# A change to a kernel

A Trainium2 kernel in raw Bass. Each change is traced through the code before it is run; then its result is given, and at the end why.

## The inputs

From the reference program:

~~~python
D_MODEL = 1024
BATCH = 1
SEQ = 256
DEPTH = 1
N_META = 16
CHUNK = 128
META_PAD = (-N_META) % CHUNK
RET_HEADS = 8
RET_DK = 64
RET_DV = 128
RET_QK_W = RET_HEADS * RET_DK
RET_V_W = RET_HEADS * RET_DV
MLA_HEADS = 8
MLA_Q_RANK = 384
MLA_KV_RANK = 256
MLA_NOPE = 64
MLA_ROPE = 32
MLA_DV = 64
MLA_QK = MLA_NOPE + MLA_ROPE
D_FF = ((-(-8 * D_MODEL // 3) + 255) // 256) * 256
ROPE_BASE = 10000.0
RMS_EPS = 1e-6
GN_EPS = 1e-5
SPLIT_SIZES = (RET_QK_W, RET_QK_W, RET_V_W, RET_V_W, MLA_Q_RANK, MLA_KV_RANK, MLA_ROPE, D_MODEL, D_MODEL)
SPLIT_IDX = tuple(int(s) for s in np.cumsum(SPLIT_SIZES)[:-1])
D_IN = int(sum(SPLIT_SIZES))
DEPTH_2 = 2
N_EVEN = (DEPTH_2 + 1) // 2
N_ODD = DEPTH_2 // 2
MIX_W = D_MODEL
A_WIDTH = MIX_W // 2
A_GROUPS = 8
A_GDIM = A_WIDTH // A_GROUPS
B_WIDTH = MIX_W // 2
B_HEADS = 8
B_HDIM = B_WIDTH // B_HEADS
QBLOCK = 128
C_HEADS = 4
C_V = MIX_W // C_HEADS
C_QK = C_V // 2
C_CHUNK = 128
CONV_W = 4
D_FF_2 = 4 * D_MODEL
EPS = 1e-6
def setup_inputs(seed=0):
    out = dict(first_inputs(seed))
    for name, value in second_inputs(seed + 1).items():
        if name != "x":
            out[name + "_2"] = value
    return out
def setup_inputs(seed=0):
    import zlib
    import numpy as np
    out = dict(_drawn_inputs(seed))
    spreads = {}
    factors = {'norm_mix_w': 2.985,
     'ret_gn_w': 6.405,
     'mla_q_norm_w': 8.0,
     'mla_kv_norm_w': 8.0,
     'norm_ffn_w': 3.245,
     'sg_ln_g_2': 3.972,
     'sg_ln_b_2': 8.0,
     'sb_q_norm_g_2': 5.48,
     'sb_k_norm_g_2': 5.459,
     'od_conv_b_2': 8.0,
     'od_i_b_2': 64.0,
     'od_out_norm_g_2': 3.643}
    for name, (base, spread) in spreads.items():
        noise = np.random.default_rng([zlib.crc32(name.encode()), seed]).standard_normal(out[name].shape)
        drawn = base * np.exp(spread * noise) if base else spread * noise
        out[name] = jnp.asarray(drawn.astype(out[name].dtype))
    for name, factor in factors.items():
        out[name] = (out[name] * factor).astype(out[name].dtype)
    return out
~~~

## The kernel

This version passes the check below. Parts that the changes do not touch are left out, as marked.

~~~python
from contextlib import ExitStack
import concourse.bass as bass
from concourse import mybir
F32 = mybir.dt.float32
F32R = mybir.dt.float32r
ALU = mybir.AluOpType
ACT = mybir.ActivationFunctionType
AX_X = mybir.AxisListType.X
P = 128
D = 1024
KT = D // P
S = 256
META = 16
L = S + META
HEADS = 8
# ... lines 16 to 18 left out
WARM = 10
AHEAD = 3
# ... lines 21 to 34 stand in the diff
    LATE_COLS[_name] = (_at, _w)
    _at += _w
N_LATE = _at
PAR_COLS = {}
# ... lines 39 to 49 stand in the diff
        self.base, self.here, self.i, self.per = {}, {}, None, {}
    def value(self, name):
        v = self.base.get(name, 0) + self.here.get(name, 0)
        return v if self.i is None or not self.per.get(name) else self.i * self.per[name] + v
    def post(self, ins, name):
        ins.then_inc(self.sems[name], 1)
        self.here[name] = self.here.get(name, 0) + 1
        self.engine.wait_ge(self.sems[name], self.value(name))
    def run(self, ins):
        self.post(ins, self.step)
# ... lines 60 to 80 left out
def plan_chunks(w):
    chunks, index = [], {}
    def add(name, *parts):
        index[name] = len(chunks)
        chunks.append(parts)
# ... lines 86 to 125 left out
    for j in (2, 3, 0, 1):
        add(f"za{j}", cols(ev, 256 * j, 256))
# ... lines 128 to 132 left out
    add("gates", cols(od, 3072, 8))
# ... lines 134 to 140 left out
def build(nc, w, params, consts, late, ln_gb, out):
# ... lines 142 to 144 left out
    for n, parts in enumerate(chunks):
        total[n % RING] += 32 if n == in_halves else 16 * len(parts)
# ... lines 147 to 149 left out
    with ExitStack() as ctx:
        def sb(name, shape, dt=F32):
            return ctx.enter_context(nc.sbuf_tensor(name, shape, dt))
        sems = Sems(lambda name: ctx.enter_context(nc.semaphore(name)))
        raw = sb("raw", [P, RING, W_CHUNK])
        whi = sb("whi", [P, RING, W_CHUNK], F32R)
        wlo = sb("wlo", [P, RING, W_CHUNK], F32R)
        x_all = sb("x_all", [P, KT, L])
# ... lines 158 to 164 stand in the diff
        small = sb("small", [P, 72])
        reg = {k: sb(k, [P, n]) for k, n in REGION.items()}
        proj = ctx.enter_context(nc.psum_tensor("proj", [P, 4, 512], F32))
        aux = ctx.enter_context(nc.psum_tensor("aux", [P, 4, 512], F32))
        def C(name):
            a, n = CONST_COLS[name]
            return cst[:, a:a + n]
        def V(name, j=0):
            a, _ = PAR_COLS[name]
            return par[:, a + j:a + j + 1]
        late_at = CONST_COLS["rot_ret"][0]
        def LC(name):
            a, n = LATE_COLS[name]
            return cst[:, late_at + a:late_at + a + n]
        def f(name, a, *dims):
            n = 1
            for d in dims:
                n *= d
            ap = reg[name][:, a:a + n]
            if len(dims) == 1:
                return ap
            if len(dims) == 2:
                return ap.rearrange("p (a b) -> p a b", a=dims[0])
            return ap.rearrange("p (a b c) -> p a b c", a=dims[0], b=dims[1])
# ... lines 189 to 191 left out
        def turned(k):
            return proj[:, k - 2, 0:L] if k in (4, 5) else aux[:, k % 6, 0:L]
# ... lines 194 to 200 stand in the diff
        gat = small[:, 32:48]
        stat = small[:, 48:54]
        both_gains = small[:, 64:72]
        x_tok = f("f1", 0, 3, D)
        warm = f("f3", 0, P)
        sq = f("f2", 0, KT, L)
# ... lines 207 to 221 stand in the diff
        k_all = f("f2", 0, 8, L)
        v_feat = f("f1", 2048, 4, L)
        v_tok = f("f6", 0, 3, 512)
        prob = f("f1", 2048, 2, 2, L)
        pt = f("f6", 1536, 3, S)
# ... lines 227 to 236 stand in the diff
        M1 = dict(tag="m1", n=D_MLP // 256, kt=2, k0=D_FF // P + D_MLP // 256)
        loop_first = {d["tag"]: index[d["tag"] + "A0"] for d in (FFN, M0, M1)}
# ... lines 239 to 247 left out
        order = {n: j for j, n in enumerate(turns_of_banks)}
# ... lines 249 to 252 left out
        def _(sp):
            def load(n, i=None):
                if n >= RING:
                    sp.wait_ge(sems["lo_ready"], at(lambda m: m - RING + 1, n, i))
                off = 0
                for part in chunks[n]:
# ... lines 259 to 261 left out
                    for rows in ((0, P),) if n != in_halves else ((0, P // 2), (P // 2, P)):
                        rows = slice(*rows)
                        sp.dma_start(dst[rows], src(c)[rows]).then_inc(sems[f"raw_landed{n % RING}"], 16)
# ... lines 265 to 267 left out
            for half, x_sem, w_sem in ((0, "x_left", "first_left"), (1, "x_right", "raw_landed0")):
                c = slice(512 * half, 512 * half + 512)
                sp.dma_start(x_tok[0:META, 0, c], meta[:, c]).then_inc(sems[x_sem], 16)
                sp.dma_start(x_tok[META:P, 0, c], x[0:P - META, c]).then_inc(sems[x_sem], 16)
                sp.dma_start(x_tok[:, 1, c], x[P - META:2 * P - META, c]).then_inc(sems[x_sem], 16)
                sp.dma_start(x_tok[0:META, 2, c], x[S - META:S, c]).then_inc(sems[x_sem], 16)
                sp.dma_start(raw[:, 0, 1024 * half:1024 * half + 1024].rearrange("p (k n) -> p k n", k=4),
                             first[:, 4 * half:4 * half + 4]).then_inc(sems[w_sem], 16)
            load(1)
# ... lines 277 to 282 stand in the diff
                    load(n)
                turns = (d["n"] - 2) // 2
                with sp.Fori(0, turns) as i:
# ... lines 286 to 289 left out
            for d, tag in ((FFN, "ffn"), (M0, "m0"), (M1, "m1")):
# ... lines 291 to 293 left out
                if tag == "ffn":
                    sp.wait_ge(sems["q_mla_roped"], 1)
                    sp.dma_start(cst[:, late_at:late_at + N_LATE], late).then_inc(sems["late_in"], 16)
                stream(d)
                n += 2 * d["n"]
                if tag == "ffn":
                    sp.wait_ge(sems["merged"], 1)
                    sp.dma_start(f("f6", 0, 8, P), w["sg_w_2"][0].rearrange("g t s -> t g s")).then_inc(sems["sg_in"], 16)
                    sp.dma_start(f("f6", 1024, 2, 512), ln_gb).then_inc(sems["sg_in"], 16)
            for j in range(4):
                c, b = j // 2 * 512, j % 2
                sp.wait_ge(sems["out_ready"], j + 1)
                sp.dma_start(out[0, b * P:(b + 1) * P, c:c + 512], f("f4", 512 * j, 512)).then_inc(sems["stored"], 16)
            sp.wait_ge(sems["stored"], 64)
        @block.tensor
        def _(pe):
            mm = nc.tensor.matmul
            def split_mm(o, w_of, x_of, kt, first=True, last=True, skip=False, gate=None):
                ins = None
                for k in range(kt):
                    if gate:
                        gate(k)
                    for j, (a, b) in enumerate(((0, 0), (0, 1), (1, 0))):
                        ins = mm(o, w_of(a, k), x_of(b, k), start=first and k == 0 and j == 0,
# ... lines 318 to 339 left out
            def project(name, blocks=2, src=u, t0=0, t=L, kt=KT, width=256, m=P, step=P, off=0, gate=None, between=None):
                n = index[name]
                _, b = begin(n)
# ... lines 343 to 349 left out
            def project_tokens(name, width=256, gate=None):
                n = index[name]
                _, b = begin(n)
# ... lines 353 to 379 left out
            for k in range(KT):
# ... lines 381 to 384 left out
                for b, (t, m) in enumerate(KEY_BLOCKS):
                    ins = nc.tensor.transpose(turned(k)[:, t:t + m], x_tok[0:m, b, k * P:(k + 1) * P], C("ident")[0:m, 0:m])
                ins.then_inc(sems["x_turned"], 1)
            for j in range(WARM // 2):
                mm(proj[:, 0, 0:P], warm, warm, start=True, stop=True)
# ... lines 390 to 408 left out
            for j in range(2):
                ins = mm(aux[:, j, :], C("rot_ret"), preq[:, 2 * j:2 * j + 2, :], start=True, stop=True)
            ins.then_inc(sems["q_rotated"], 1)
            project("rk1")
            project("rv0")
            read_out("rk1")
            pe.wait_ge(sems["q_roped"], 1)
            for j in range(4):
                ins = mm(aux[:, j, 0:L], C("rot_ret"), prek[:, j, :], start=True, stop=True)
            ins.then_inc(sems["k_rotated"], 1)
            for j in range(1, 4):
# ... lines 420 to 435 stand in the diff
            finish(split_mm(proj[:, b + 1, 0:L], lambda a, k: W(a, n, 0, KT, 256)[:, k, P:2 * P], lambda a, k: u[:, a, k, :], KT))
            n2 = index["c2"]
            _, b = begin(n2)
# ... lines 439 to 470 stand in the diff
                    for j in range(3):
                        mm(proj[:, b, 0:S], C("ones"), low_sq[:, j * S:(j + 1) * S], start=j == 0, stop=j == 2)
# ... lines 473 to 482 stand in the diff
                for q in range(4):
                    ins = split_mm(proj[0:96, b + q // 2, (q % 2) * S:(q % 2 + 1) * S],
                                   lambda a, k: W(a, n, 0, 3, 384)[:, k, 96 * q:96 * q + 96],
                                   lambda a, k: v[:, a, k, :], 3)
                finish(ins)
# ... lines 488 to 497 stand in the diff
                    pe.wait_ge(sems["lo_ready"], n + 1)
# ... lines 499 to 514 left out
            pe.wait_ge(sems["gn_root"], 1)
            for j in range(4):
                ins = mm(aux[0:96, j, :], C("rot_mla")[0:96, :], q_pre[0:96, 2 * j:2 * j + 2, :], start=True, stop=True)
# ... lines 518 to 522 left out
            for h in range(HEADS):
                if h % 4 == 0:
                    pe.wait_ge(sems["q_sin"], h // 4 + 1)
                ins = mm(aux[:, h // 2, (h % 2) * S:(h % 2 + 1) * S], C("ident")[0:8, h:h + 1].to_broadcast([8, P]), rows8,
# ... lines 527 to 530 left out
            for b, (t, m) in enumerate(KEY_BLOCKS):
                for q in range(4):
                    ins = nc.tensor.transpose(aux[0:m, b, q * P:(q + 1) * P], v_feat[:, q, t:t + m], C("ident"))
# ... lines 534 to 550 left out
                        ins = nc.tensor.transpose(o, prob[:, h % 2, b, t:t + m], C("ident"))
                ins.then_inc(sems["prob_turned"], 1)
            def mla_values(h):
                pe.wait_ge(sems["pt_ready"], h + 1)
                p0 = 64 * (h % 2)
# ... lines 556 to 571 left out
            for c in range(2):
                n = index[f"mo{c}"]
                _, b = begin(n)
# ... lines 575 to 646 left out
                ins = nc.tensor.transpose(aux[:, 2 + g // 4, (g % 4) * P:(g % 4 + 1) * P], f("f6", 0, 8, P)[:, g, :], C("ident"))
# ... lines 648 to 664 left out
            sb_q, sb_k, sb_v = f("f3", 0, 4, S), f("f3", 1024, 4, S), f("f5", 0, 2, 512)
            def sb_scores(a):
                if a >= 2:
                    pe.wait_ge(sems["sb_attn"], a - 1)
                for e in range(2):
                    p0, z = 64 * e, sb_z(a)[:, e]
# ... lines 671 to 706 left out
            _, b = begin("mixed")
# ... lines 708 to 716 left out
            _, b = begin("ya_turn")
# ... lines 718 to 749 left out
                    ins = nc.tensor.transpose(aux[0:4, 1 + j, b * P:(b + 1) * P], gat[:, 8 * b + 4 * j:8 * b + 4 * j + 4], C("ident"))
            ins.then_inc(sems["gates_turned"], 1)
            project("qk1", t0=META, t=S)
            rows = f("f6", 1536, 3, S)
            pe.wait_ge(sems["rows_ready"], 1)
            for b in range(2):
                ins = nc.tensor.transpose(aux[:, 0, 4 * b:4 * b + 4], rows[0:4, 0, b * P:(b + 1) * P], C("ident")[0:4, 0:4])
# ... lines 757 to 770 left out
            def o_scores(h):
# ... lines 772 to 775 left out
                mm(bank[:, S:S + P], oqk[:, 4 + h, P:S], oqk[:, h, P:S], start=True, stop=True).then_inc(sems["o_scores"], 1)
# ... lines 777 to 823 left out
            for k in range(KT):
                if k % 2 == 0:
                    pe.wait_ge(sems["final_ready"], k // 2 + 1)
                for b in range(2):
                    bank = proj[:, 2 * b + k // 4, :]
                    ins = nc.tensor.transpose(bank[:, (k % 4) * P:(k % 4 + 1) * P], x2[:, k, b * P:(b + 1) * P], C("ident"))
# ... lines 830 to 832 left out
        def _(eng):
# ... lines 834 to 846 left out
            def root(src, dst, scale, eps_ap, name):
                A.post(act(dst, src, ACT.Sqrt, bias=eps_ap, scale=scale), name)
            def read_out(name):
                eng.wait_ge(sems["proj_free"], order[index.get(name, name)] + 1)
            nc.scalar.dma_start(cst[:, 0:2 * P], consts[:, 0:2 * P]).then_inc(sems["ident_in"], 16)
            nc.scalar.dma_start(par[:, :], params).then_inc(sems["par_in"], 16)
            eng.wait_ge(sems["small_ready"], 1)
            eng.wait_ge(sems["par_in"], 16)
            def scaled(k):
                eng.wait_ge(sems["x_turned"], k + 1)
                A.post(act(u[:, 0, k, :], turned(k), ACT.Copy, scale=V("norm_mix", k)), "u_hi")
# ... lines 858 to 862 left out
                scaled(k)
# ... lines 864 to 870 stand in the diff
                A.post(act(sq[:, 2 * c:2 * c + 2, :], x_all[:, 2 * c:2 * c + 2, :], ACT.Square), "sq_ready")
# ... lines 872 to 885 stand in the diff
                root(proj[:, b + 1, 0:L], r_all[:, 2, :], 1.0 / 256, eps, "root_ready")
                for j in range(3):
# ... lines 888 to 902 stand in the diff
                else:
                    read_out(name)
                    t = th_m[:, 2 * (h - 4):2 * (h - 4) + 2, :]
# ... lines 906 to 916 stand in the diff
            def soft(h):
                eng.wait_ge(sems["neg_max"], h + 1)
                for b in range(2):
                    ins = act(prob[:, h % 2, b, :], aux[:, b, 0:L], ACT.Exp, bias=nb[:, b:b + 1], scale=96.0 ** -0.5,
# ... lines 921 to 925 left out
            for h in range(HEADS):
                name = f"gr{h}" if h < 4 else f"ro{h - 4}"
                if h + 1 < HEADS:
                    soft(h + 1)
                pump(index[name])
                if h == 0:
                    eng.wait_ge(sems["chunk_used"], index["ukv"] + 1)
                    eng.wait_ge(sems["y_ret_val"], 1)
                    A.post(act(v[:, 0, :, :], rg, ACT.Copy, scale=0.5), "y_ret_hi")
                if h < 4:
                    read_out(name)
                    t = yr[:, 2 * h:2 * h + 2, :]
                    A.post(act(t, t, ACT.Tanh, scale=0.5), "gate_tanh")
# ... lines 939 to 945 left out
            for j in range(4):
                eng.wait_ge(sems["merged"], j + 1)
                A.post(act(v[:, 0, 2 * j:2 * j + 2, :], yr[:, 2 * j:2 * j + 2], ACT.Copy, scale=0.5), "merged_hi")
# ... lines 949 to 1127 left out
        def _(eng):
            G = Lane(eng, sems, "pool_step")
            gp = nc.gpsimd
            eng.wait_ge(sems["kr_roped"], 1)
# ... lines 1132 to 1134 left out
            G.post(gp.tensor_tensor(q_pre[0:96], q_pre[0:96], bc(C("cos_mla")[0:96, META:L], 8), ALU.mult), "q_cos")
        @block.vector
        def _(eng):
            ve = nc.vector
            B = Lane(eng, sems, "dve_step")
            done = [0]
            free = [0]
            def tt(o, a, b, op):
                return ve.tensor_tensor(o, a, b, op)
            def stt(o, a, s, b, op0, op1):
                return ve.scalar_tensor_tensor(out=o, in0=a, scalar=s, in1=b, op0=op0, op1=op1)
            def ts(o, a, s, op, s2=None, op2=None):
                return ve.tensor_scalar(o, a, s, s2, op) if op2 is None else ve.tensor_scalar(o, a, s, s2, op, op2)
# ... lines 1148 to 1169 left out
            B.post(ve.memset(warm, 0.0), "warm_ready")
            def keep(k):
                B.post(ve.tensor_copy(x_all[:, k, :], turned(k)), "x_ready")
            def first_lo(k):
                eng.wait_ge(sems["u_hi"], k + 1)
                ins = stt(u[:, 1, k, :], turned(k), V("norm_mix", k), hi32(u[:, 0, k, :]), ALU.mult, ALU.subtract)
# ... lines 1176 to 1179 left out
            def lo_pair(c, gain, norm_no, x=x2, t0=META):
                for k in (2 * c, 2 * c + 1):
                    eng.wait_ge(sems["u_hi"], 8 * norm_no + k + 1)
                    ins = stt(u[:, 1, k, t0:L], x[:, k, :], gain(k), hi32(u[:, 0, k, t0:L]), ALU.mult, ALU.subtract)
# ... lines 1184 to 1202 left out
            for k in range(4, KT):
                keep(k)
# ... lines 1205 to 1212 stand in the diff
            rq = r1[:, META:L]
            for c in range(2):
# ... lines 1215 to 1220 left out
            B.run(tt(q_ret, rot, bc(C("sin_ret")[:, META:L], 4), ALU.mult))
            B.run(tt(preq, preq, bc(C("cos_ret")[:, META:L], 4), ALU.mult))
# ... lines 1223 to 1228 stand in the diff
            B.run(tt(k_ret, aux[:, :, 0:L], bc(C("sin_ret"), 4), ALU.mult))
            B.run(tt(prek, prek, bc(C("cos_ret"), 4), ALU.mult))
            B.post(tt(k_ret, k_ret, prek, ALU.add), "k_roped")
            for c in range(1, 4):
# ... lines 1233 to 1243 stand in the diff
            b = arrive("c2")
            B.run(tt(ackv[:, 1, :], proj[:, b, 0:L], r1, ALU.mult))
# ... lines 1246 to 1252 stand in the diff
                eng.wait_ge(sems["root_ready"], 3)
                B.run(ve.reciprocal(r_all[:, 1, 0:S], r_all[:, 1, 0:S]))
                freed(ve.reciprocal(r_all[:, 2, :], r_all[:, 2, :]))
            def low_lo():
                for j in range(3):
                    eng.wait_ge(sems["low_hi"], j + 1)
                    B.run(stt(v[:, 1, j, :], acq[:, j, :], V("q_norm", j), hi32(v[:, 0, j, :]), ALU.mult, ALU.subtract))
                for j in range(2):
                    eng.wait_ge(sems["low_hi"], j + 4)
                    ins = stt(ckv_split(1, j), ackv[:, j, :], V("kv_norm", j), hi32(ckv_split(0, j)), ALU.mult, ALU.subtract)
# ... lines 1263 to 1289 stand in the diff
                    low_lo()
                if h < 4:
# ... lines 1292 to 1307 stand in the diff
                freed(tt(q_pre[0:96, 4 * j:4 * j + 4, :], src, bc(r_all[0:96, 1, 0:S], 4), ALU.mult))
            def kv_part(half):
                if half == 0:
                    pump(index["ukv"])
                if half < 3:
                    eng.wait_ge(sems["kv_mm"], half + 1)
                else:
                    eng.wait_ge(sems["chunk_used"], index["ukv"] + 1)
                b = 2 * (half % 2)
                if half < 2:
                    for e in range(2):
                        ins = tt(pairs[0:64, e, 2 * half:2 * half + 2, :], proj[64 * e:64 * e + 64, b:b + 2, 0:L],
                                 bc(rkv[64 * e:64 * e + 64, :], 2), ALU.mult)
                        if e == 0:
                            B.run(ins)
                    B.post(ins, "kv_half")
                elif half == 2:
                    B.post(tt(v_feat[:, 0:2, :], proj[:, b:b + 2, 0:L], bc(rkv, 2), ALU.mult), "kv_half")
                else:
                    freed(tt(v_feat[:, 2:4, :], proj[:, b:b + 2, 0:L], bc(rkv, 2), ALU.mult))
# ... lines 1328 to 1340 stand in the diff
                eng.wait_ge(sems["q_mla_rotated"], e + 1)
                B.post(tt(q_all[0:96, heads], auxh[0:96, heads], bc(C("sin_mla")[0:96, META:L], 4), ALU.mult), "q_sin")
            kv_part(2)
            kv_part(3)
            for e in range(2):
                heads = slice(4 * e, 4 * e + 4)
                eng.wait_ge(sems["gn_spread"], e + 1)
                ins = tt(rg[:, heads], rg[:, heads], auxh[:, heads], ALU.mult)
# ... lines 1349 to 1352 left out
            B.post(tt(q_all[0:96], q_all[0:96], q_pre[0:96], ALU.add), "q_mla_roped")
            def soft_max(h):
                eng.wait_ge(sems["mla_scores"], h + 1)
                B.run(ve.reduce_max(mx, aux[:, 0:2, 0:L], AX_X))
                B.post(ts(nb, mx, -(96.0 ** -0.5), ALU.mult), "neg_max")
                eng.wait_ge(sems["mla_exp"], h + 1)
                B.run(ve.reciprocal(rs, sums))
                for b in range(2):
                    ins = ts(prob[:, h % 2, b, :], prob[:, h % 2, b, :], rs[:, b:b + 1], ALU.mult)
# ... lines 1362 to 1365 left out
            for h in range(HEADS):
                eng.wait_ge(sems["prob_turned"], h + 1)
                B.run(ve.tensor_copy(pt[:, 0:2, :], aux[:, 2, :].rearrange("p (a t) -> p a t", a=2)))
                B.post(ve.tensor_copy(pt[0:META, 2, :], aux[0:META, 3, 0:S]), "pt_ready")
                if h + 1 < HEADS:
                    soft_max(h + 1)
                eng.wait_ge(sems["mla_out"], h + 1)
                p0 = 64 * (h % 2)
                B.post(ve.tensor_copy(o_mla(h // 2)[p0:p0 + 64, :], aux[p0:p0 + 64, 3, S:2 * S]), "o_mla_ready")
# ... lines 1375 to 1506 left out
            B.run(ve.tensor_copy(ident_r, C("ident")))
            B.run(ts(mask_r, LC("mask_strict")[:, 0:P], 1.0, ALU.subtract, MASKED, ALU.mult))
            za_part(2)
            B.run(ve.tensor_copy(f("f5", 0, 16, 64)[0:16], C("ident")[0:16, 0:16][:, :, None].to_broadcast([16, 16, 64])))
# ... lines 1511 to 1578 left out
            rows, cum, ones_row = f("f6", 1536, 3, S)[0:4], f("f6", 1280, S)[0:4], f("f6", 1024, S)[0:4]
# ... lines 1580 to 1696 left out
            add_blocks("oo", lambda k: V("mlp2", 8 + k), 5)
            norm_scale(5)
            hidden_layer(M1, 2)
def host_constants():
    import numpy as np
    def rope(half, rows):
        inv = np.float32(10000.0) ** (-np.arange(half, dtype=np.float32) / np.float32(half))
        ang = np.arange(L, dtype=np.float32)[None, :] * inv[rows % half][:, None]
        return np.cos(ang), np.sin(ang)
    def rotation(size, starts, half):
        m = np.zeros((P, size), np.float32)
# ... lines 1708 to 1712 left out
    p = np.arange(P)
    one = np.ones((P, P), np.float32)
    cr, sr = rope(32, p)
    cm, sm = rope(16, p[:32])
# ... lines 1717 to 1727 stand in the diff
        pick[h, h] = 1.0
    lates = {"mask_strict": p[:, None] < t, "mask_causal": p[:, None] <= t, "pick_head": pick.reshape(P, 512)}
    late = np.concatenate([np.asarray(lates[k], np.float32) for k in LATE_COLS], 1)
    return np.ascontiguousarray(consts), np.ascontiguousarray(late)
def packed_vectors(a):
    import numpy as np
    def col(x):
# ... lines 1735 to 1746 stand in the diff
    return params, ln_gb
_WHOLE = ["x", "meta_tokens", "w_in", "w_ret_out", "w_uq", "w_uk", "w_uv", "w_mla_out", "w_o", "w_ffn_gate", "w_ffn_up",
          "w_ffn_down", "mlp_w1_2", "mlp_w2_2", "ev_w_in_2", "ev_w_out_2", "sg_w_2", "od_w_in_2", "od_w_out_2"]
def kernel(**inputs):
# ... lines 1751 to 1755 left out
    host = {k: _np.asarray(v) for k, v in inputs.items()}
    arrays, w = {}, {}
    def give(name, a):
        a = _np.ascontiguousarray(a)
        arrays[f"in_{name}_dram"] = a
        return nc.dram_tensor(f"in_{name}_dram", a.shape, _mybir.dt.from_np(a.dtype), kind="ExternalInput").ap()
# ... lines 1762 to 1764 left out
    consts, late = host_constants()
    extra = [give(n, a) for n, a in (("params", params), ("consts", consts), ("late", late), ("ln_gb", ln_gb))]
    out = nc.dram_tensor("out_0_dram", (1, S, D), _mybir.dt.float32, kind="ExternalOutput").ap()
# ... lines 1768 to 1770 left out
~~~

## The check

Each version is built for the chip and then run in the instruction-level simulator with its race detector on. The run must end, and the outputs must be finite and agree with the reference within bounds. A version can fail by a data race, a semaphore race, a deadlock, NaN or inf, wrong values, a read of memory that it has not written, or a refusal by the build. The simulator fills memory that was never written with NaN and refuses most reads of bytes that still belong to an earlier tile.

## Change 1, to the kernel above

~~~diff
--- before.py
+++ after.py
@@ -21,14 +21,18 @@
 EPS, GN_EPS = 1e-6, 1e-5
 MASKED = 1e30
 KEY_BLOCKS = [(0, 128), (128, 128), (256, 16)]
+LINE = 2 * S
+REACH = S + P
+COPIES = 32
 CONST_COLS = {}
 _at = 0
 for _name, _w in (("ident", 128), ("ones", 128), ("pick16", 30), ("neg_tri", 128), ("neg_ones", 128),
                   ("rot_ret", 128), ("rot_mla", 96), ("cos_ret", L), ("sin_ret", L), ("cos_mla", L),
-                  ("sin_mla", L), ("rel", 3 * S), ("pick8", 16)):
+                  ("sin_mla", L), ("centre", 128), ("pick8", 16)):
     CONST_COLS[_name] = (_at, _w)
     _at += _w
 N_CONST = _at
+N_FREE = 3 * S
 LATE_COLS = {}
 _at = 0
 for _name, _w in (("mask_strict", 384), ("mask_causal", 384), ("pick_head", 512)):
@@ -39,11 +43,11 @@
 _at = 0
 for _name, _w in (("norm_mix", 8), ("gn", 8), ("q_norm", 3), ("kv_norm", 2), ("ffn", 8), ("final", 8),
                   ("mix2", 16), ("mlp2", 16), ("conv_w", 32), ("conv_b", 8), ("on", 8), ("sb_q", 1),
-                  ("sb_k", 1), ("sg_b", 8), ("decay_f", 8), ("decay_b", 8), ("i_b", 4), ("f_b", 4)):
+                  ("sb_k", 1), ("sg_b", 8), ("decay_meta", 2), ("decay_line", 2), ("i_b", 4), ("f_b", 4)):
     PAR_COLS[_name] = (_at, _w)
     _at += _w
 N_PAR = _at
-REGION = {"f1": 3200, "f2": 2176, "f3": 2112, "f4": 2112, "f5": 2048, "f6": 2304}
+REGION = {"f1": 3136, "f2": 2176, "f3": 2112, "f4": 2112, "f5": 2048, "f6": 2304}
 class Lane:
     def __init__(self, engine, sems, step):
         self.engine, self.sems, self.step = engine, sems, step
@@ -158,7 +162,7 @@
         x2 = x_all[:, :, META:L]
         u = sb("u", [P, 2, KT, L], F32R)
         v = sb("v", [P, 2, KT, S], F32R)
-        cst = sb("cst", [P, N_CONST])
+        cst = sb("cst", [P, N_CONST + N_FREE])
         par = sb("par", [P, N_PAR])
         r_all = sb("r_all", [P, 3, L])
         kr = sb("kr", [P, L])
@@ -194,7 +198,7 @@
         def bc(ap, n):
             return ap[:, None, :].to_broadcast([ap.shape[0], n, ap.shape[1]])
         eps, gn_eps, one = small[:, 0:1], small[:, 1:2], small[:, 2:3]
-        lgf, lgb = small[:, 4:12], small[:, 12:20]
+        lg_meta, lg_fwd, lg_bwd = small[:, 4:6], small[0:8, 6:7], small[0:8, 7:8]
         mx, nb, sums, rs = small[:, 20:22], small[:, 22:24], small[:, 24:26], small[:, 26:28]
         r_tok = small[:, 28:30]
         qg8 = small[:, 30:31]
@@ -207,15 +211,21 @@
         preq, prek = f("f4", 0, 4, S), f("f4", 4 * S, 4, L)
         q_ret, k_ret = f("f3", 0, 4, S), f("f3", 4 * S, 4, L)
         rv_feat = f("f2", 0, 8, L)
-        rv_tok = f("f1", 0, 3, D)
+        rv_tok, rv_meta = f("f1", 0, 2, D), f("f1", 2 * D, 2, P)
         low = f("f5", 0, 3 * S + 2 * L + L)
         acq, ackv, akr = f("f5", 0, 3, S), f("f5", 3 * S, 2, L), f("f5", 3 * S + 2 * L, L)
         low_sq = f("f4", 800, 3 * S + 2 * L)
-        dec = f("f6", 0, 3, S)
-        sd = f("f6", 3 * S, 2, 3, S)
+        line, gamma = f("f6", 0, LINE)[0:8], f("f6", LINE, LINE)[0:8]
+        rel_meta = f("f5", 0, S)
+        sd = f("f6", 0, 2, 2, S)
+        sd_meta = f("f6", 4 * S, 2, S)
         rows16 = f("f6", 2048, S)[0:16]
-        o_ret = f("f2", 0, 8, S)
-        d_sq = f("f1", 0, 8, S)
+        d_sq = f("f2", 0, 8, S)
+        free = cst[:, N_CONST:N_CONST + N_FREE]
+        dec_pairs = [f("f6", 6 * S, 2, REACH), free.rearrange("p (a t) -> p a t", a=2), f("f1", 2304, 2, REACH)]
+        def decays(h):
+            ap = dec_pairs[h // 2 % 3][:, h % 2, :]
+            return bass.AP(ap.tensor, ap.offset, [ap.ap[0], [P, 2], [1, S]])
         rg = f("f4", 0, 8, S)
         th_m = f("f5", 0, 8, S)
         q_all, q_pre = f("f1", 0, 8, S), f("f3", 0, 8, S)
@@ -227,10 +237,11 @@
         rows8 = f("f6", 0, S)[0:8]
         yr = f("f3", 0, 8, S)
         def o_mla(a):
-            return C("rel")[:, a * S:(a + 1) * S] if a < 3 else kr[:, 0:S]
+            return free[:, a * S:(a + 1) * S] if a < 3 else kr[:, 0:S]
         ident_r, mask_r = v[:, 0, 4, 0:P], v[:, 0, 4, P:2 * P]
         def sb_z(a):
             return aux[:, 2 * (a % 2):2 * (a % 2) + 2, 0:384]
+        gamma_rows = nc.dram_tensor("gamma_rows", [HEADS, COPIES, LINE], F32).ap()
         block = ctx.enter_context(nc.Block())
         FFN = dict(tag="ffn", n=D_FF // P, kt=1, k0=0)
         M0 = dict(tag="m0", n=D_MLP // 256, kt=2, k0=D_FF // P)
@@ -277,6 +288,8 @@
             load(2)
             load(3)
             sp.dma_start(cst[:, 2 * P:N_CONST], consts[:, 2 * P:N_CONST]).then_inc(sems["const_in"], 16)
+            sp.dma_start(line, consts[0:8, N_CONST:N_CONST + LINE]).then_inc(sems["line_in"], 16)
+            sp.dma_start(rel_meta, consts[:, N_CONST + LINE:N_CONST + LINE + S]).then_inc(sems["line_in"], 16)
             def stream(d):
                 g = loop_first[d["tag"]]
                 for n in range(g, g + 3):
@@ -420,16 +433,19 @@
                 project(f"rv{j}")
             pe.wait_ge(sems["k_roped"], 1)
             project("c0", t0=META, t=S)
-            for b, (t, m) in enumerate(KEY_BLOCKS):
+            for b in range(2):
                 for hh in range(2):
-                    j = 2 * b + hh
-                    if j == 0:
+                    if b == hh == 0:
                         read_out("rv3")
-                    if j >= 4:
-                        pe.wait_ge(sems["rv_tok_ready"], j - 3)
                     for q in range(4):
-                        ins = nc.tensor.transpose(aux[0:m, j % 4, q * P:(q + 1) * P], rv_feat[:, 4 * hh + q, t:t + m], C("ident"))
+                        ins = mm(aux[:, 2 * b + hh, q * P:(q + 1) * P], rv_feat[:, 4 * hh + q, META + b * P:META + (b + 1) * P],
+                                 C("centre"), start=True, stop=True)
                     ins.then_inc(sems["rv_turned"], 1)
+            pe.wait_ge(sems["rv_tok_ready"], 1)
+            for h in range(HEADS):
+                p0 = 32 * (h % 4)
+                ins = mm(aux[p0:p0 + META, 0, (h // 4) * P:(h // 4 + 1) * P], rv_feat[:, h, 0:META], C("centre"), start=True, stop=True)
+            ins.then_inc(sems["rv_turned"], 1)
             n = index["c1"]
             _, b = begin(n)
             split_mm(proj[:, b, 0:S], lambda a, k: W(a, n, 0, KT, 256)[:, k, 0:P], lambda a, k: u[:, a, k, META:L], KT)
@@ -439,32 +455,47 @@
             split_mm(proj[:, b, 0:L], lambda a, k: W(a, n2, 0, KT, 160)[:, k, 0:P], lambda a, k: u[:, a, k, :], KT)
             finish(split_mm(proj[0:96, b + 1, 0:L], lambda a, k: W(a, n2, 0, KT, 160)[:, k, 64:160], lambda a, k: u[:, a, k, :], KT))
             def ret_scores(h):
-                b, p0 = 2 * (h % 2), 64 * (h % 2)
-                if h >= 2:
-                    pe.wait_ge(sems["o_ready"], h - 1)
-                for j, (t, m) in enumerate(KEY_BLOCKS):
-                    o = aux[:, b, j * S:(j + 1) * S] if j < 2 else aux[0:m, b + 1, 0:S]
-                    ins = mm(o, k_ret[p0:p0 + 64, h // 2, t:t + m], q_ret[p0:p0 + 64, h // 2, :], start=True, stop=True)
+                p0 = 64 * (h % 2)
+                for j in range(2):
+                    t = META + P * (1 - j)
+                    ins = mm(aux[:, 2 * (h % 2), j * S:(j + 1) * S], k_ret[p0:p0 + 64, h // 2, t:t + P], q_ret[p0:p0 + 64, h // 2, :],
+                             start=True, stop=True)
                 ins.then_inc(sems["ret_scores"], 1)
             def ret_values(h):
                 pe.wait_ge(sems["sd_ready"], h + 1)
-                for j, (t, m) in enumerate(KEY_BLOCKS):
-                    ins = mm(aux[:, 2 * (h % 2) + 1, S:2 * S], rv_tok[0:m, j, h * P:(h + 1) * P], sd[0:m, h % 2, j, :],
-                             start=j == 0, stop=j == 2)
+                if h >= 2:
+                    pe.wait_ge(sems["y_ret_part"], h - 1)
+                    pe.wait_ge(sems["d_sq_ready"], h - 1)
+                o, q0 = aux[:, 1, (h % 2) * S:(h % 2 + 1) * S], 32 * (h % 4)
+                mm(o, rv_meta[q0:q0 + META, h // 4, :], sd_meta[q0:q0 + META, h // 4, :], start=True, stop=False)
+                for j in range(2):
+                    ins = mm(o, rv_tok[:, 1 - j, h * P:(h + 1) * P], sd[:, h % 2, j, :], start=False, stop=j == 1)
                 ins.then_inc(sems["ret_out"], 1)
+            def square_sum(h):
+                pe.wait_ge(sems["d_sq_ready"], h + 1)
+                ins = mm(aux[0:8, 3, 0:S], C("pick8")[:, 7 - h:15 - h], d_sq[:, h, :], start=h == 0, stop=h == HEADS - 1)
+                if h == HEADS - 1:
+                    ins.then_inc(sems["gn_var"], 1)
+            pe.wait_ge(sems["rv_tok_ready"], 4)
+            for h in range(HEADS):
+                p0, q0 = 64 * (h % 2), 32 * (h % 4)
+                ins = mm(aux[q0:q0 + META, 3, (h // 4) * S:(h // 4 + 1) * S], k_ret[p0:p0 + 64, h // 2, 0:META],
+                         q_ret[p0:p0 + 64, h // 2, :], start=True, stop=True)
+            ins.then_inc(sems["meta_scores"], 1)
             read_out("c2")
+            mm(aux[0:96, 1, 0:L], C("rot_mla")[64:96, :], akr[64:96, :], start=True, stop=True).then_inc(sems["kr_rotated"], 1)
             pe.wait_ge(sems["rv_tok_ready"], 5)
-            mm(aux[0:96, 2, 0:L], C("rot_mla")[64:96, :], akr[64:96, :], start=True, stop=True).then_inc(sems["kr_rotated"], 1)
-            pe.wait_ge(sems["rv_tok_ready"], 6)
             ret_scores(0)
             for h in range(HEADS):
                 def heads():
+                    if h == 0:
+                        pe.wait_ge(sems["kr_roped"], 1)
                     ret_values(h)
                     if h + 1 < HEADS:
-                        if h == 0:
-                            pe.wait_ge(sems["kr_roped"], 1)
                         ret_scores(h + 1)
                 project(f"rg{h}" if h < 4 else f"gm{h - 4}", t0=META, t=S, between=heads)
+                if h:
+                    square_sum(h - 1)
                 if h == 0:
                     _, b = begin("low_norm")
                     pe.wait_ge(sems["low_sq_ready"], 1)
@@ -473,10 +504,7 @@
                     for j in range(2):
                         ins = mm(proj[:, b + 1, 0:L], C("ones"), low_sq[:, 3 * S + j * L:3 * S + (j + 1) * L], start=j == 0, stop=j == 1)
                     ins.then_inc(sems["low_sumsq"], 1)
-            pe.wait_ge(sems["o_ready"], 8)
-            for j in range(4):
-                ins = mm(aux[:, j, :], C("ones"), o_ret[:, 2 * j:2 * j + 2, :], start=True, stop=True)
-            ins.then_inc(sems["gn_sum"], 1)
+            square_sum(HEADS - 1)
             def query_chunk(j):
                 n = index[f"uq{j}"]
                 _, b = begin(n)
@@ -488,10 +516,6 @@
             pe.wait_ge(sems["low_done"], 1)
             query_chunk(0)
             query_chunk(1)
-            pe.wait_ge(sems["d_sq_ready"], 1)
-            for h in range(HEADS):
-                ins = mm(aux[0:8, 0, 0:S], C("pick8")[:, 7 - h:15 - h], d_sq[:, h, :], start=h == 0, stop=h == HEADS - 1)
-            ins.then_inc(sems["gn_var"], 1)
             def kv_half(half):
                 n = index["ukv"]
                 if half == 0:
@@ -864,7 +888,6 @@
             eng.wait_ge(sems["raw_landed0"], 16)
             A.post(act(whi[:, 0, 1024:2048], raw[:, 0, 1024:2048], ACT.Copy), "hi_ready")
             done[0] = 1
-            A.post(act(small[:, 4:20], par[:, PAR_COLS["decay_f"][0]:PAR_COLS["decay_f"][0] + 16], ACT.Exp), "lg_ready")
             pump(index["rq0"] - AHEAD + 1)
             for c in range(4):
                 eng.wait_ge(sems["x_ready"], 2 * c + 2)
@@ -872,14 +895,26 @@
             pump(index["rq0"] - AHEAD + 2)
             eng.wait_ge(sems["sumsq"], 1)
             root(aux[:, 0, 0:L], r_all[:, 0, :], 1.0 / D, eps, "root_ready")
+            def load_decays(a):
+                for q in range(0, P, COPIES):
+                    rows = bass.AP(gamma_rows.tensor, 2 * a * COPIES * LINE + P - 1 - q, [[LINE - 1, COPIES], [COPIES * LINE, 2], [1, REACH]])
+                    nc.scalar.dma_start(dec_pairs[a % 3][q:q + COPIES], rows).then_inc(sems[f"dec_landed{a}"], 16)
             for name in ("rq0", "rq1", "rk0", "rk1", "rv0", "rv1", "rv2", "rv3", "c0", "c1", "c2"):
                 pump(index[name])
+                if name == "rk1":
+                    A.post(act(small[:, 4:8], par[:, PAR_COLS["decay_meta"][0]:PAR_COLS["decay_meta"][0] + 4], ACT.Exp), "lg_ready")
+                if name == "rv0":
+                    eng.wait_ge(sems["gamma_arg"], 1)
+                    A.post(act(gamma, gamma, ACT.Exp), "gamma_ready")
+                    nc.scalar.dma_start(gamma_rows, gamma[:, None, :].to_broadcast([HEADS, COPIES, LINE])).then_inc(sems["gamma_out"], 16)
+                    for g in range(2):
+                        A.post(act(sd_meta[:, g, :], rel_meta, ACT.Exp, scale=lg_meta[:, g:g + 1]), "dec_meta")
+                if name == "rv1":
+                    eng.wait_ge(sems["gamma_out"], 16)
+                    for a in range(3):
+                        load_decays(a)
             read_out("c2")
             A.post(act(low_sq, low[:, 0:3 * S + 2 * L], ACT.Square), "low_sq_ready")
-            def decay(h):
-                eng.wait_ge(sems["dec_arg"], h + 1)
-                A.run(act(dec[:, 0:2, :], dec[:, 0:2, :], ACT.Exp))
-                A.post(act(dec[0:META, 2, :], dec[0:META, 2, :], ACT.Exp), "dec_ready")
             def low_norm(b):
                 eng.wait_ge(sems["low_sumsq"], 1)
                 root(proj[:, b, 0:S], r_all[:, 1, 0:S], 1.0 / 384, eps, "root_ready")
@@ -888,15 +923,17 @@
                     A.post(act(v[:, 0, j, :], acq[:, j, :], ACT.Copy, scale=V("q_norm", j)), "low_hi")
                 for j in range(2):
                     A.post(act(ckv_split(0, j), ackv[:, j, :], ACT.Copy, scale=V("kv_norm", j)), "low_hi")
-            decay(0)
             for h in range(HEADS):
-                if h + 1 < HEADS:
-                    decay(h + 1)
                 name = f"rg{h}" if h < 4 else f"gm{h - 4}"
                 pump(index[name])
                 b = 2 * (order[index.get(name, name)] % 2)
                 if h == 1:
                     low_norm(2 * (order["low_norm"] % 2))
+                if h == 3:
+                    eng.wait_ge(sems["sd_ready"], 2)
+                    load_decays(3)
+                eng.wait_ge(sems["ret_out"], h + 1)
+                A.post(act(d_sq[:, h, :], aux[:, 1, (h % 2) * S:(h % 2 + 1) * S], ACT.Square), "d_sq_ready")
                 if h < 4:
                     eng.wait_ge(sems["gate_scaled"], h + 1)
                     A.post(act(proj[:, b:b + 2, 0:S], rg[:, 2 * h:2 * h + 2, :], ACT.Tanh, scale=0.5), "gate_tanh")
@@ -906,11 +943,9 @@
                     A.post(act(t, t, ACT.Tanh, scale=0.5), "gate_tanh")
             pump(index["uq0"])
             pump(index["uq1"])
-            eng.wait_ge(sems["d_ready"], 1)
-            A.post(act(d_sq, o_ret, ACT.Square), "d_sq_ready")
             pump(index["ukv"])
             eng.wait_ge(sems["gn_var"], 1)
-            A.post(act(rows8, aux[0:8, 0, 0:S], ACT.Sqrt, bias=gn_eps[0:8], scale=1.0 / P), "gn_root")
+            A.post(act(rows8, aux[0:8, 3, 0:S], ACT.Sqrt, bias=gn_eps[0:8], scale=1.0 / P), "gn_root")
             eng.wait_ge(sems["v_turned"], 1)
             A.run(act(v_tok[:, 0:2, :], aux[:, 0:2, :], ACT.Copy))
             A.post(act(v_tok[0:META, 2, :], aux[0:META, 2, :], ACT.Copy), "v_tok_ready")
@@ -1205,8 +1240,6 @@
             B.run(tt(both_gains, par[:, PAR_COLS["final"][0]:PAR_COLS["final"][0] + KT],
                      par[:, PAR_COLS["mix2"][0]:PAR_COLS["mix2"][0] + KT], ALU.mult))
             pump(index["rq0"] - AHEAD + 2)
-            eng.wait_ge(sems["lg_ready"], 1)
-            B.run(ts(small[:, 4:12], small[:, 4:12], -1.0, ALU.mult))
             eng.wait_ge(sems["root_ready"], 1)
             r1 = r_all[:, 0, :]
             B.post(ve.reciprocal(r1, r1), "rms_ready")
@@ -1223,6 +1256,11 @@
             B.post(tt(q_ret, q_ret, preq, ALU.add), "q_roped")
             b = arrive("rk1")
             freed(tt(prek[:, 2:4, :], proj[:, b:b + 2, 0:L], bc(r1, 2), ALU.mult))
+            eng.wait_ge(sems["lg_ready"], 1)
+            eng.wait_ge(sems["line_in"], 32)
+            B.run(ts(small[:, 4:7], small[:, 4:7], -1.0, ALU.mult))
+            B.run(ts(gamma, line, lg_fwd, ALU.mult))
+            B.post(stt(gamma, line, lg_bwd, gamma, ALU.mult, ALU.min), "gamma_arg")
             b = arrive("rv0")
             freed(tt(rv_feat[:, 0:2, :], proj[:, b:b + 2, 0:L], bc(r1, 2), ALU.mult))
             eng.wait_ge(sems["k_rotated"], 1)
@@ -1233,11 +1271,13 @@
                 b = arrive(f"rv{c}")
                 freed(tt(rv_feat[:, 2 * c:2 * c + 2, :], proj[:, b:b + 2, 0:L], bc(r1, 2), ALU.mult))
             b = arrive("c0")
+            eng.wait_ge(sems["dec_meta"], 2)
             freed(tt(acq[:, 0:2, :], proj[:, b:b + 2, 0:S], bc(rq, 2), ALU.mult))
-            for j in range(6):
-                m = KEY_BLOCKS[j // 2][1]
+            for j in range(4):
                 eng.wait_ge(sems["rv_turned"], j + 1)
-                B.post(ve.tensor_copy(rv_tok[0:m, j // 2, 512 * (j % 2):512 * (j % 2 + 1)], aux[0:m, j % 4, :]), "rv_tok_ready")
+                B.post(ve.tensor_copy(rv_tok[:, j // 2, 512 * (j % 2):512 * (j % 2 + 1)], aux[:, j, :]), "rv_tok_ready")
+            eng.wait_ge(sems["rv_turned"], 5)
+            B.post(ve.tensor_copy(rv_meta, aux[:, 0, 0:S].rearrange("p (a t) -> p a t", a=2)), "rv_tok_ready")
             b = arrive("c1")
             B.run(tt(acq[:, 2, :], proj[:, b, 0:S], rq, ALU.mult))
             freed(tt(ackv[:, 0, :], proj[:, b + 1, 0:L], r1, ALU.mult))
@@ -1246,7 +1286,7 @@
             freed(tt(akr[64:96, :], proj[64:96, b + 1, 0:L], r1[64:96, :], ALU.mult))
             eng.wait_ge(sems["kr_rotated"], 1)
             krr = kr[64:96, :]
-            B.run(tt(krr, aux[64:96, 2, 0:L], C("sin_mla")[64:96, :], ALU.mult))
+            B.run(tt(krr, aux[64:96, 1, 0:L], C("sin_mla")[64:96, :], ALU.mult))
             B.run(tt(akr[64:96, :], akr[64:96, :], C("cos_mla")[64:96, :], ALU.mult))
             B.post(tt(krr, krr, akr[64:96, :], ALU.add), "kr_roped")
             def low_norm():
@@ -1263,27 +1303,19 @@
                     if j == 0:
                         B.run(ins)
                 B.post(ins, "low_done")
-            rel = C("rel").rearrange("p (a t) -> p a t", a=3)
-            def decay_arg(h):
-                B.run(ts(dec[:, 0:2, :], rel[:, 0:2, :], lgf[:, h:h + 1], ALU.mult))
-                B.run(ts(dec[0:META, 2, :], rel[0:META, 2, :], lgf[0:META, h:h + 1], ALU.mult))
-                B.run(stt(dec[:, 0:2, :], rel[:, 0:2, :], lgb[:, h:h + 1], dec[:, 0:2, :], ALU.mult, ALU.min))
-                B.post(stt(dec[0:META, 2, :], rel[0:META, 2, :], lgb[0:META, h:h + 1], dec[0:META, 2, :], ALU.mult, ALU.min), "dec_arg")
             def decayed(h):
-                eng.wait_ge(sems["dec_ready"], h + 1)
                 eng.wait_ge(sems["ret_scores"], h + 1)
-                b = 2 * (h % 2)
-                B.run(stt(sd[:, h % 2, 0:2, :], aux[:, b, :].rearrange("p (a t) -> p a t", a=2), 0.125, dec[:, 0:2, :],
-                          ALU.mult, ALU.mult))
-                B.post(stt(sd[0:META, h % 2, 2, :], aux[0:META, b + 1, 0:S], 0.125, dec[0:META, 2, :], ALU.mult, ALU.mult), "sd_ready")
-            decay_arg(0)
+                if h % 2 == 0:
+                    eng.wait_ge(sems[f"dec_landed{h // 2}"], 16 * P // COPIES)
+                B.post(stt(sd[:, h % 2], aux[:, 2 * (h % 2), :].rearrange("p (a t) -> p a t", a=2), 0.125, decays(h), ALU.mult, ALU.mult),
+                       "sd_ready")
+            def y_part(h):
+                eng.wait_ge(sems["ret_out"], h + 1)
+                B.post(stt(rg[:, h, :], aux[:, 1, (h % 2) * S:(h % 2 + 1) * S], V("gn", h), rg[:, h, :], ALU.mult, ALU.mult), "y_ret_part")
+            eng.wait_ge(sems["meta_scores"], 1)
+            B.run(stt(sd_meta, aux[:, 3, :].rearrange("p (a t) -> p a t", a=2), 0.125, sd_meta, ALU.mult, ALU.mult))
             decayed(0)
-            decay_arg(1)
             for h in range(HEADS):
-                eng.wait_ge(sems["ret_out"], h + 1)
-                B.post(ve.tensor_copy(o_ret[:, h, :], aux[:, 2 * (h % 2) + 1, S:2 * S]), "o_ready")
-                if h + 1 < HEADS:
-                    decayed(h + 1)
                 if h == 1:
                     low_norm()
                 if h == 2:
@@ -1292,16 +1324,16 @@
                     pb = arrive(f"rg{h}")
                     g2 = rg[:, 2 * h:2 * h + 2, :]
                     B.post(tt(g2, proj[:, pb:pb + 2, 0:S], bc(rq, 2), ALU.mult), "gate_scaled")
+                    decayed(h + 1)
                     eng.wait_ge(sems["gate_tanh"], h + 1)
                     freed(stt(g2, proj[:, pb:pb + 2, 0:S], 1.0, g2, ALU.add, ALU.mult))
                 else:
+                    if h + 1 < HEADS:
+                        decayed(h + 1)
                     pb = arrive(f"gm{h - 4}")
                     freed(tt(th_m[:, 2 * (h - 4):2 * (h - 4) + 2, :], proj[:, pb:pb + 2, 0:S], bc(rq, 2), ALU.mult))
-                if h + 2 < HEADS:
-                    decay_arg(h + 2)
-            eng.wait_ge(sems["gn_sum"], 1)
+                y_part(h)
             auxh = aux[:, :, :].rearrange("p a (b t) -> p (a b) t", b=2)
-            B.post(stt(o_ret, auxh, -1.0 / P, o_ret, ALU.mult, ALU.add), "d_ready")
             def query_part(j):
                 pb = arrive(f"uq{j}")
                 src = proj[0:96, pb:pb + 2, :].rearrange("p a (b t) -> p (a b) t", b=2)
@@ -1328,13 +1360,10 @@
             rkv = r_all[:, 2, :]
             pairs = k_all.rearrange("p (a e) t -> p e a t", e=2)
             query_part(0)
-            for h in range(HEADS):
-                B.run(stt(rg[:, h, :], o_ret[:, h, :], V("gn", h), rg[:, h, :], ALU.mult, ALU.mult))
             query_part(1)
-            eng.wait_ge(sems["d_sq_ready"], 1)
-            kv_part(0)
             eng.wait_ge(sems["gn_root"], 1)
             B.post(ve.reciprocal(rows8, rows8), "gn_factor")
+            kv_part(0)
             kv_part(1)
             for e in range(2):
                 heads = slice(4 * e, 4 * e + 4)
@@ -1717,11 +1746,12 @@
     cos_m, sin_m = np.ones((P, L), np.float32), np.zeros((P, L), np.float32)
     cos_m[64:96], sin_m[64:96] = cm, sm
     pair = (p[:, None] // 64 + 14 == np.arange(30)[None, :]).astype(np.float32)
-    rel = np.stack([META + np.arange(S)[None, :] - (p[:, None] + t) for t, _ in KEY_BLOCKS], 1)
+    rel_meta = np.maximum(META + np.arange(S)[None, :] - p[:, None] % 32, 0).astype(np.float32)
+    line = np.broadcast_to(np.arange(LINE, dtype=np.float32)[None, :] + 1 - S, (P, LINE))
     parts = {"ident": np.eye(P), "ones": one, "pick16": pair, "neg_tri": -np.tril(one), "neg_ones": -one,
              "rot_ret": rotation(P, (0, 64), 32), "rot_mla": rotation(96, (64,), 16), "cos_ret": cr, "sin_ret": sr,
-             "cos_mla": cos_m, "sin_mla": sin_m, "rel": rel.reshape(P, 3 * S), "pick8": np.repeat(np.arange(16)[None] == 7, P, 0)}
-    consts = np.concatenate([np.asarray(parts[k], np.float32) for k in CONST_COLS], 1)
+             "cos_mla": cos_m, "sin_mla": sin_m, "centre": np.eye(P) - one / P, "pick8": np.repeat(np.arange(16)[None] == 7, P, 0)}
+    consts = np.concatenate([np.asarray(parts[k], np.float32) for k in CONST_COLS] + [line, rel_meta], 1)
     t = np.concatenate([np.arange(S), np.arange(P)])[None, :]
     pick = np.zeros((P, 4, P), np.float32)
     for h in range(4):
@@ -1735,12 +1765,15 @@
         return np.reshape(x, (-1, P)).T
     def rows(x):
         return np.broadcast_to(np.reshape(x, (1, -1)), (P, np.size(x)))
+    fwd, bwd = np.ravel(a["ret_decay_fwd"]), np.ravel(a["ret_decay_bwd"])
+    decay_line = np.zeros((P, 2), np.float32)
+    decay_line[0:HEADS, 0], decay_line[0:HEADS, 1] = fwd, bwd
     parts = {"norm_mix": col(a["norm_mix_w"]), "gn": col(a["ret_gn_w"]), "q_norm": col(a["mla_q_norm_w"]),
              "kv_norm": col(a["mla_kv_norm_w"]), "ffn": col(a["norm_ffn_w"]), "final": col(a["norm_final_w"]),
              "mix2": col(a["mix_norm_g_2"]), "mlp2": col(a["mlp_norm_g_2"]), "conv_w": col(a["od_conv_w_2"]),
              "conv_b": col(a["od_conv_b_2"]), "on": col(a["od_out_norm_g_2"]),
              "sb_q": col(np.tile(np.ravel(a["sb_q_norm_g_2"]), 2)), "sb_k": col(np.tile(np.ravel(a["sb_k_norm_g_2"]), 2)),
-             "sg_b": col(a["sg_b_2"]), "decay_f": rows(a["ret_decay_fwd"]), "decay_b": rows(a["ret_decay_bwd"]),
+             "sg_b": col(a["sg_b_2"]), "decay_meta": np.repeat(np.reshape(fwd, (2, 4)), 32, 1).T, "decay_line": decay_line,
              "i_b": rows(a["od_i_b_2"]), "f_b": rows(a["od_f_b_2"])}
     params = np.ascontiguousarray(np.concatenate([parts[k] for k in PAR_COLS], 1))
     ln_gb = np.ascontiguousarray(np.stack([rows(a["sg_ln_g_2"]), rows(a["sg_ln_b_2"])], 1))
~~~

### Trace

1. Hunks, in order.
- Constants: `rel` leaves `CONST_COLS`, `centre` joins, `N_FREE` = 768 columns are appended to `cst`; `decay_f/b` (16 columns) become `decay_meta`, `decay_line` (4); f1 is 3136.
- Views: `line`, `gamma`, `sd`, `sd_meta`, `dec_pairs[0]` in f6; `rel_meta` in f5; `d_sq` moves to f2; `rv_meta`, `dec_pairs[2]` in f1; `dec_pairs[1]` in `free`; new DRAM `gamma_rows`.
- SP: two DMAs on `line_in`.
- PE: centred value turning, meta scores in bank 3, scores in banks 0/2, outputs in bank 1 halves, `square_sum` in bank 3.
- ACT: `lg_ready`, `gamma_ready`, `dec_meta`, `load_decays`, `d_sq` per head.
- DVE: `gamma_arg`, `decayed`, `y_part`; `gn_factor` before `kv_part(0)`.
- Host: new tables.

2. Space. At RING 4 and W_CHUNK 2048 (as the four loads and the 2048-wide first chunk suggest; their definitions are left out), the three rings take 98304 bytes, the regions 13888·4 = 55552, `x_all` 8704, `u` 17408, `v` 16384, `cst` (1998+768)·4 = 11064, `par` 139·4 = 556, `r_all` 3264, `kr` 1088, `small` 288. The sum is 212612, against about 212992 usable. It fits.

3. Does the skewed load address correctly? Offset `P - 1 - q` with row step 511 gives partition p = q+r the copy r at column 127−p. Reach 384 ends at column 510 for p = 0 and 383 for p = 127, inside 512. Element c holds distance c−128−p. `decays` adds 128j: j = 0 gives t−p−128, the block at META+128; j = 1 gives t−p. `ret_scores` uses `t = META + P * (1 - j)` and the values use `rv_tok[:, 1 - j]`. They agree. The DMA shapes are [32,2,384] on both sides.

4. Decay signs. Columns 4:8 become exp; 4:7 are negated, so `lg_meta` and `lg_fwd` are negative and `lg_bwd` positive. The min takes the negative branch for either sign of distance. `decay_meta` puts head h at quadrant h%4, column h//4, matching `q0` and `h // 4`. The meta distance 16+s−p%32 is positive on the 16 rows used.

5. DMA ordering. `line_in` reaches 32 before DVE reads `line`; ACT reads `rel_meta` after `gamma_arg`, which follows. `gamma_out` 16 precedes `load_decays`. Each `dec_landed{a}` receives 4·16 = 64, and the wait is 16·128/32 = 64. The reload at h = 3 overwrites `dec_pairs[0]` after `sd_ready` 2, so heads 0 and 1 have read it. The first `sd` write covers `line` and `gamma`, but it waits for `dec_landed0`, later than the gamma DMA.

6. Aliases. `acq` covers `rel_meta`; `eng.wait_ge(sems["dec_meta"], 2)` closes it. `d_sq` covers `rv_feat`; `ret_out` follows PE's last read there. `dec_pairs[2]` lies in old `x_tok`; ACT has waited for every `x_turned`. `k_all` overwrites `d_sq` in `kv_part(0)`, now after `gn_root`, hence after `gn_var`. `late` occupies 1280 columns from `rot_ret`, short of `free`, which starts 1456 columns on. The Pool lane's lines after `kr_roped` are left out.

7. Unwritten rows. DVE reads all of `aux[:, 0, 0:S]` for `rv_meta` and all of bank 3 for `sd_meta`, although matmuls write 16 rows per quadrant. The four `rv_turned` groups earlier wrote all 128 partitions of banks 0 to 3, so the other rows hold finite data and are never contracted.

8. Row tiles. Meta scores use K = 64 at partition 0 or 64; heads h and h+4 share a quadrant and a parity, so no quadrant of bank 3 receives two row tiles. In bank 1 the K = 16 and K = 128 matmuls differ in tiling mode, and head h+1's K = 16 matmul follows head h's through `sd_ready` h+2, whose DVE instruction waits for `ret_scores` h+2, posted by PE after `ret_values(h)`. `square_sum` accumulates in bank 3 from h = 0 to 7 with no other start there.

9. Deadlock? Trip 0: `decayed(0)` precedes the loop, `heads` gives `ret_out` 1 and `ret_scores` 2, then `decayed(1)`. Trip 4: PE needs `sd_ready` 5 (DVE trip 3), `y_ret_part` 3 and `d_sq_ready` 3, all earlier. Trip 7 needs `sd_ready` 8, from trip 6. The `gn_root` wait before `kv_part(0)` depends on ACT's `pump(index["ukv"])`, whose slots were already released by earlier DVE pumps if AHEAD behaves as named; the pump body is left out. No cycle shows.

10. Bank 1. Output: `aux[:, 1, (h % 2) * S:(h % 2 + 1) * S]`. For h = 1 PE waits for `sd_ready` 2 alone; for h = 2 it adds `y_ret_part` 1 and `d_sq_ready` 1, heads up to 0. Is head h−1's reading ordered before head h's write? DVE posts `sd_ready` 2 in `decayed(1)`, and only later runs `y_part(0)`, reading bank 1 columns 0:256. PE may write columns 256:512 of bank 1 during it. ACT's Square of head 0 also reads bank 1 with nothing before `ret_values(1)` waiting for it. The byte ranges are disjoint, but all four quadrants are shared.

11. Is disjointness enough? The Trainium skill's PSUM page says that two engines on one bank and quadrant collide even at disjoint columns, reads against reads included. ACT's `d_sq` and DVE's `y_part` both wait only for `ret_out` h+1 and read the very same bytes, also unordered. The removed code alternated banks 1 and 3 and waited for `o_ready` before reuse, so this is new. Middle trip h = 4: PE waits through head 2 while head 3's reads remain open.

12. After the loop, are bank 1 reads closed before the rotations write it? `y_part(7)` precedes `query_part(0)` on DVE, and PE waits for `gn_root`; the lines between are left out, though the proj pair's reuse by the kv halves appears to order it.

13. Weighing: values, addresses, counts and aliases close. The remaining fault is bank 1, first at head 0's readers against each other and against head 1's writes, and no printed wait closes it. Byte-level ordering alone would pass, so a pass stays possible; the forecast is a PSUM bank conflict among unordered accesses.

Verdict before the run: it fails with a data race (chance of passing: 47 in 100).

### Result

The version failed with a data race.

~~~text
PsumBankConflict: PSUM bank conflict (core 0): PE WRITE(aux) and the earlier DVE READ(aux) both use PSUM bank 5, partitions 0-31, and nothing orders them: the earlier instruction is DVE instruction #74 and engine PE is only synchronized with DVE instructions through #73.
Prior Instruction I-6914 : DVE TensorScalarPtr wait:S[ret_out]>=1 out=[dt.float32@f4_set:[[2112, 128], [1, 256]]] in=[dt.float32@aux_set+512:[[2048, 128], [1, 256]], dt.float32@par_set+8:[[139, 128], [1, 1]], dt.float32@f4_set:[[2112, 128], [1, 256]]] op0=AluOpType.mult reverse0=False op1=AluOpType.mult reverse1=False apply_transpose=False is_tensor_scalar_addr=False is_scalar_tensor_tensor=True is_tensor_tensor_scan=False negate_second_output=False  update:S[y_ret_part]++1
Current Instruction I-1148 :  PE Matmult wait:S[sd_ready]>=2 out=[dt.float32@aux_set+768:[[2048, 128], [1, 256]]] in=[dt.float32@f6_set+74752:[[2304, 16], [1, 256]], dt.float32@f1_set+102400:[[3136, 16], [1, 128]]] start_tensor_calc=True stop_tensor_calc=False tile_size=(32, 128) tile_position=(32, 0) 
~~~

## Trying a fix

Step 10 found it: PE's `ret_values(1)`, writing at 768 after `sd_ready` 2, is unordered with DVE #74, `y_part(0)`, reading at 512 in bank 5, `aux` bank 1. Both previous readers must be awaited. For `gm` heads, step 11's same-bank readers need ordering too.

~~~diff
--- before.py
+++ after.py
@@ -464,7 +464,7 @@
             def ret_values(h):
                 pe.wait_ge(sems["sd_ready"], h + 1)
-                if h >= 2:
-                    pe.wait_ge(sems["y_ret_part"], h - 1)
-                    pe.wait_ge(sems["d_sq_ready"], h - 1)
+                if h >= 1:
+                    pe.wait_ge(sems["y_ret_part"], h)
+                    pe.wait_ge(sems["d_sq_ready"], h)
                 o, q0 = aux[:, 1, (h % 2) * S:(h % 2 + 1) * S], 32 * (h % 4)
                 mm(o, rv_meta[q0:q0 + META, h // 4, :], sd_meta[q0:q0 + META, h // 4, :], start=True, stop=False)
@@ -1312,4 +1312,5 @@
             def y_part(h):
                 eng.wait_ge(sems["ret_out"], h + 1)
+                eng.wait_ge(sems["d_sq_ready"], h + 1)
                 B.post(stt(rg[:, h, :], aux[:, 1, (h % 2) * S:(h % 2 + 1) * S], V("gn", h), rg[:, h, :], ALU.mult, ALU.mult), "y_ret_part")
             eng.wait_ge(sems["meta_scores"], 1)
~~~

Each write of output h now follows both reads of output h-1, and DVE's read follows ACT's. `d_sq_ready` h+1 needs only `ret_out` h+1 and ACT's pump; `y_part(h-1)` ends DVE trip h-1, whose printed waits precede PE's `heads` of trip h, so no cycle shows. No storage or increment changes. The left-out pump and project bodies, and the ordering after `y_part(7)`, remain the risk, as does a later fault the first stop hid. Chance of passing: 77 in 100.

The patched version passed the check.

The pass confirms that the added waits complete and that no reported bank conflict remains; the patched version was not run on a chip. The patch cures the fault, giving up the overlap of head h's output matmuls with head h-1's reads. PE's own `d_sq_ready` wait adds no order once DVE has its new wait: `y_ret_part` h then covers both reads. The try's "`d_sq_ready` h+1 needs only `ret_out` h+1 and ACT's pump" is too narrow: Square(h) also follows ACT's earlier trips with their waits, `low_norm` at h = 1 and the `sd_ready` 2 wait at h = 3. The pass shows that these waits complete as well. That new wait was not tested alone, and the forecast rested partly on left-out bodies.

## Why change 1 failed

The rule that decides the case is the one step 11 takes from the PSUM page of the Trainium skill: order is owed per bank × quadrant, whatever the columns. By that page a chip is harmed if the accesses overlap: `PSUM_COLLISION` and wrong reads. Before change 1, outputs alternated between banks 1 and 3 behind `o_ready`, so a wait reaching back two heads was enough.

The trace in hindsight. Step 10 decided it, naming the reported pair.

Step 11, "also unordered", is false for heads 0 to 3: ACT posts `gate_tanh` after Square(h), and DVE waits for it before `y_part(h)`. Only heads 4 to 7 lack that order; the patched version closes this with the `d_sq_ready` wait in `y_part`. Step 13, "first at head 0's readers against each other", fails likewise.

Step 5's "The first `sd` write covers `line` and `gamma`" is false: `sd[:, 0]` spans f6 columns 0:512, which is `line` alone, and head 1's write covers `gamma` at 512:1024. Its conclusion stands, since `decayed(1)` follows `decayed(0)` and its `dec_landed0` wait.

Step 10's "nothing before `ret_values(1)` waiting for it", about ACT's Square, is likely false: the DVE compute printed just before `y_part(0)` is the `freed` that waited for `gate_tanh` 1, and PE is synchronized through #73.

Steps 9 and 12 rested on left-out lines, step 2 on assumed ring sizes. The patched version only adds or raises waits and moves no storage, so its pass also bears out that the change fits and that its own waits form no cycle.

To carry over. When results share a PSUM bank and a quadrant, check that each write is ordered, by its own wait or through a chain of others, after every other engine's earlier access there, not only after the accesses to its own columns. Before calling two readers unordered, follow the other semaphores each posts and awaits.
